# A change to a kernel

A Trainium2 kernel in Tile for eight cores. Each change is traced through the code before it is run; then its result is given, and at the end why.

## The inputs

From the reference program:

~~~python
D_MODEL = 1024
BATCH = 1
SEQ = 1024
DEPTH = 1
D_MIX = D_MODEL
D_CONV = D_MIX // 2
CONV_GROUPS = 8
D_GLA = D_MIX - D_CONV
GLA_HEADS = 4
HEAD_V = D_GLA // GLA_HEADS
HEAD_K = HEAD_V // 2
D_GLA_K = GLA_HEADS * HEAD_K
GATE_RANK = 16
GATE_NORMALIZER = 16.0
CHUNK = 64
D_FF = 2816
CONV_WIDTH = 3
EPS = 1e-6
SPLIT_SIZES = (D_CONV, D_CONV, D_CONV,
               D_GLA_K, D_GLA_K, D_GLA, D_GLA,
               GATE_RANK, GATE_RANK)
D_IN = sum(SPLIT_SIZES)
kernel_name = "hybrid_shortconv_gla_convffn_encoder"
_drawn_inputs = setup_float32
def setup_float32(seed: int = 0) -> dict:
    key = jax.random.key(0)
    ks = jax.random.split(key, 20)
    f32 = jnp.float32
    nrm = lambda k, shape, scale: jax.random.normal(k, shape, f32) * scale
    gain = lambda k, shape: 1.0 + 0.05 * jax.random.normal(k, shape, f32)
    return {
        "x": jax.random.normal(ks[0], (BATCH, SEQ, D_MODEL), f32),
        "norm_mix_pre": gain(ks[1], (DEPTH, D_MODEL)),
        "norm_mix_post": gain(ks[2], (DEPTH, D_MODEL)),
        "norm_ffn_pre": gain(ks[3], (DEPTH, D_MODEL)),
        "norm_ffn_post": gain(ks[4], (DEPTH, D_MODEL)),
        "w_in": nrm(ks[5], (DEPTH, D_MODEL, D_IN), D_MODEL ** -0.5),
        "conv_a": nrm(ks[6], (DEPTH, CONV_WIDTH, D_CONV), CONV_WIDTH ** -0.5),
        "gate_up_fwd": nrm(ks[7], (DEPTH, GATE_RANK, D_GLA_K), GATE_RANK ** -0.5),
        "gate_bias_fwd": nrm(ks[8], (DEPTH, D_GLA_K), 0.1),
        "gate_up_bwd": nrm(ks[9], (DEPTH, GATE_RANK, D_GLA_K), GATE_RANK ** -0.5),
        "gate_bias_bwd": nrm(ks[10], (DEPTH, D_GLA_K), 0.1),
        "gla_head_norm": gain(ks[11], (DEPTH, HEAD_V)),
        "w_out": nrm(ks[12], (DEPTH, D_MIX, D_MODEL), D_MIX ** -0.5),
        "w_up": nrm(ks[13], (DEPTH, D_MODEL, 2 * D_FF), D_MODEL ** -0.5),
        "conv_ffn": nrm(ks[14], (DEPTH, CONV_WIDTH, 2 * D_FF), CONV_WIDTH ** -0.5),
        "w_down": nrm(ks[15], (DEPTH, D_FF, D_MODEL), D_FF ** -0.5),
    }
def setup_float32(seed=0):
    import zlib
    import numpy as np
    out = dict(_drawn_inputs(seed))
    spreads = {}
    factors = {'gate_bias_fwd': 4.621, 'gate_bias_bwd': 4.306}
    for name, (base, spread) in spreads.items():
        noise = np.random.default_rng([zlib.crc32(name.encode()), seed]).standard_normal(out[name].shape)
        drawn = base * np.exp(spread * noise) if base else spread * noise
        out[name] = jnp.asarray(drawn.astype(out[name].dtype))
    for name, factor in factors.items():
        out[name] = (out[name] * factor).astype(out[name].dtype)
    return out
def setup_inputs():
    return {k: jnp.asarray(v).astype(jnp.bfloat16) for k, v in setup_float32(0).items()}
~~~

## The kernel

This version passes the check below. Parts that the changes do not touch are left out, as marked.

~~~python
import math
import concourse.bass as bass
from concourse import mybir
from concourse.libnrt import (
    TRN2_NUM_CORES_PER_NODE,
    PhysicalAddress,
    get_dma_mask_from_physical,
    logical_to_physical_core_id,
)
from concourse.kernels.custom_comms.operand import DstId, remote_transfer
BF = mybir.dt.bfloat16
F32 = mybir.dt.float32
ACT = mybir.ActivationFunctionType
OP = mybir.AluOpType
ET = mybir.EngineType
P = 128
T = 1024
D = 1024
KT = 8
DFF = 2816
HF = DFF // 2
NF = HF // P
EPS = 1e-6
OWN = 130
OWX = 132
def input_shard_spec():
    return {
        "gate_up_fwd": (None, None, ("core_a", "core_b")),
        "gate_up_bwd": (None, None, ("core_a", "core_b")),
        "gate_bias_fwd": (None, ("core_a", "core_b")),
        "gate_bias_bwd": (None, ("core_a", "core_b")),
    }
class Peers:
    def __init__(self, arm):
        self.r = arm.logical % 8
        self.base = arm.logical - self.r
        self.par = arm.node_id_4 & 1
        self.me = arm.pa.phys
    def phys(self, r):
        return logical_to_physical_core_id(self.base + r, self.par, trn_type="TRN2")
    def mask(self, r):
        return get_dma_mask_from_physical(self.me, self.phys(r))
    def mask_from(self, a, b):
        return get_dma_mask_from_physical(self.phys(a), self.phys(b))
    def send(self, r, mask, sem, src, dst):
        pa = PhysicalAddress.from_phys(self.phys(r))
        return remote_transfer(
            dst_ids=[DstId(rid=pa.rid, pnc=pa.pnc)],
            dma_engine_mask=mask,
            remote_sem=sem.sem,
            src=src,
            dst=dst,
        )
    def spread(self, n=2):
        taken, masks = 0, {}
        order = sorted(range(8), key=lambda d: bin(self.mask(d)).count("1"))
        for d in order:
            free = self.mask(d) & ~taken
            mine = [e for e in range(16) if free >> e & 1][:n]
            assert len(mine) == n
            masks[d] = sum(1 << e for e in mine)
            taken |= masks[d]
        return masks
def kernel(tc, ins, outs):
    nc = tc.nc
# ... lines 66 to 76 left out
    with contextlib.ExitStack() as st:
# ... lines 78 to 84 left out
        def ps(shape, dt=F32):
            return psum.tile(shape, dt, tag="ps", name="ps")
        mst = contextlib.ExitStack()
        mix = mst.enter_context(tc.sbuf_pool(name="mix", bufs=1))
        def after(inst, other):
            tc.add_manual_dep(
                inst.ins, other.ins.name,
                mybir.DependencyInfo(mybir.DependencyClass.Sync, mybir.DependencyReason.DATA),
                reason="bounded prefetch",
            )
        xts = [mix.tile([P, D], BF, tag="xt", bufs=8, name="xt") for _ in range(8)]
        xw = act.tile([P, D], BF, name="xw")
        prowA = const.tile([10, P], BF, name="prowA")
        wr = mix.tile([P, KT, 224], BF, tag="wr", name="wr")
        w_in_k = w_in.rearrange("(k p) c -> p k c", p=P)
        for i in range(8):
            nc.sync.dma_start(out=xts[i][:], in_=x[i * P:(i + 1) * P, :])
            if i == 0:
                nc.sync.dma_start(out=prowA[0:8, :], in_=ins["norm_mix_pre"][0].rearrange("(k p) -> k p", p=P))
            if i == 1:
                nc.sync.dma_start(out=wr[:, :, 0:64], in_=w_in_k[:, :, bass.ds(pid * 64 + 2048, 64)])
                nc.sync.dma_start(out=wr[:, :, 64:96], in_=w_in_k[:, :, 3072:3104])
        nc.sync.dma_start(out=wr[:, :, 160:224], in_=w_in_k[:, :, bass.ds(head * 64 + 1792, 64)])
        nc.sync.dma_start(out=wr[:, :, 96:160], in_=w_in_k[:, :, bass.ds(head * 64 + 1536, 64)])
        nc.sync.dma_start(out=xw[:], in_=x[bass.ds(pid * P, P), :])
        nc.scalar.preload_act_table_set("natural_log_exp_and_others")
        warm = mix.tile([P, D], BF, tag="junk", bufs=1, name="junk")
        nc.vector.memset(warm[:], 0.0)
        wps = ps([P, 512])
        for _ in range(4):
            nc.tensor.matmul(wps[:], warm[:, 0:P], warm[:, 0:512], start=True, stop=True)
        ident = const.tile([P, P], BF, name="ident")
        nc.gpsimd.memset(ident[:], 1.0)
        nc.gpsimd.affine_select(
            out=ident[:], in_=ident[:], pattern=[[1, P]], compare_op=OP.is_equal,
            fill=0.0, base=0, channel_multiplier=-1,
        )
        prow = const.tile([102, P], BF, name="prow")
        gup = const.tile([32, P], BF, name="gup")
        nc.gpsimd.memset(gup[:], 0.0)
        gp = nc.gpsimd
        gp.dma_start(out=prowA[8:9, 0:64], in_=ins["gate_bias_fwd"][0:1, :])
        gp.dma_start(out=prowA[8:9, 64:128], in_=ins["gate_bias_bwd"][0:1, :])
        gp.dma_start(out=gup[0:16, 0:64], in_=ins["gate_up_fwd"][0])
        gp.dma_start(out=gup[16:32, 64:128], in_=ins["gate_up_bwd"][0])
        gp.dma_start(out=prowA[9:10, :], in_=ins["gla_head_norm"][0:1, :])
        w2 = wts.tile([P, KT, 2048], BF, tag="wbig", name="w2")
        cf = ins["conv_ffn"][0]
        rows = [
            (66, 78, ins["conv_a"][0].rearrange("t (k p) -> (t k) p", p=P)),
            (78, 86, ins["norm_mix_post"][0].rearrange("(k p) -> k p", p=P)),
            (86, 94, ins["norm_ffn_pre"][0].rearrange("(k p) -> k p", p=P)),
            (94, 102, ins["norm_ffn_post"][0].rearrange("(k p) -> k p", p=P)),
        ]
        for t in range(3):
            rows.append((11 * t, 11 + 11 * t, cf[t, bass.ds(u * HF, HF)].rearrange("(k p) -> k p", p=P)))
            rows.append((33 + 11 * t, 44 + 11 * t, cf[t, bass.ds(u * HF + DFF, HF)].rearrange("(k p) -> k p", p=P)))
        for c0, s0 in ((0, 512), (512, 1024), (1024, 0), (1536, 2560)):
            for hh in range(2):
                nc.sync.dma_start(
                    out=w2[:, :, c0 + 256 * hh:c0 + 256 * hh + 256],
                    in_=w_in_k[:, :, s0 + 256 * hh:s0 + 256 * hh + 256],
                )
                for a, b, src in rows[:2]:
                    nc.sync.dma_start(out=prow[a:b, :], in_=src)
                rows = rows[2:]
        dgp = const.tile([P, KT, P], BF, name="dgp")
        wo = wts.tile([P, KT, D], BF, tag="wmid", name="wo")
        wo_v = w_out.rearrange("(k p) c -> p k c", p=P)
        pieces = []
        for k2 in range(8):
            pieces.append(nc.sync.dma_start(out=wo[:, k2:k2 + 1, :], in_=wo_v[:, k2:k2 + 1, :]))
        wug = wts.tile([P, KT, HF], BF, name="wug")
        wuv = wts.tile([P, KT, HF], BF, name="wuv")
        w_up_k = w_up.rearrange("(k p) c -> p k c", p=P)
        def bounded(inst, n=3):
            after(inst, pieces[-n])
            pieces.append(inst)
        held = []
        for c0 in range(0, HF, 256):
            n = min(256, HF - c0)
            for wt, o0 in ((wug, 0), (wuv, DFF)):
                d_ = nc.sync.dma_start(out=wt[:, :, c0:c0 + n], in_=w_up_k[:, :, bass.ds(u * HF + (o0 + c0), n)])
                bounded(d_)
                if len(pieces) == 9:
                    held.append(d_)
        ones_d = const.tile([P, P], BF, name="ones_d")
        nc.vector.memset(ones_d[:], 1.0 / D)
        ones_e = const.tile([P, P], BF, name="ones_e")
        nc.vector.memset(ones_e[:], 1.0 / P)
        sgn = const.tile([P, 2], F32, name="sgn")
        nc.vector.memset(sgn[0:64, 0:1], 1.0 / 16)
        nc.vector.memset(sgn[64:128, 0:1], -1.0 / 16)
        nc.vector.memset(sgn[0:64, 1:2], -1.0 / 16)
        nc.vector.memset(sgn[64:128, 1:2], 1.0 / 16)
        epsc = const.tile([P, 1], F32, name="epsc")
        nc.vector.memset(epsc[:], EPS)
        mhalf = const.tile([P, 2], F32, name="mhalf")
        nc.vector.memset(mhalf[:], -0.5)
        lnq = const.tile([P, 1], F32, name="lnq")
        nc.vector.memset(lnq[:], math.log(0.125))
        g_pre_t = const.tile([P, 8], F32, name="g_pre_t")
        g_pre = g_pre_t[:]
        pB = const.tile([P, 2], F32, name="pB")
        bias = pB[:, 0:1]
        hnorm = pB[:, 1:2]
        def gpre():
            ptp = ps([P, 8], BF)
            nc.tensor.transpose(ptp[:], prowA[0:8, :], ident[0:8, 0:8])
            nc.vector.tensor_copy(g_pre_t[:], ptp[:])
        def biases():
            ptb = ps([P, 10], BF)
            nc.tensor.transpose(ptb[:], prowA[:], ident[0:10, 0:10])
            nc.vector.tensor_copy(pB[:], ptb[:, 8:10])
        def rsqrt(dst, src, eps, tmp=None):
            t_ = dst if tmp is None else tmp
            nc.scalar.activation(t_, src, ACT.Ln, bias=epsc[:] if eps else 0.0)
            nc.scalar.activation(dst, t_, ACT.Exp, scale=-0.5)
        o_got = act.tile([P, 4, OWN], BF, name="o_got")
        h2 = act.tile([P, KT, OWN], BF, name="h2")
        g_got = act.tile([P, NF, P], BF, name="g_got")
# ... lines 206 to 210 left out
        def arms():
            return tc.SwitchCoreId([ET.Pool], n=TRN2_NUM_CORES_PER_NODE)
        wa = wts.tile([P, KT, 224], BF, name="wa")
        def wv():
            nc.vector.tensor_tensor(
                wa[:, :, 0:96], wr[:, :, 0:96], g_pre.unsqueeze(2).broadcast_to([P, KT, 96]), OP.mult)
        def wqk():
            nc.gpsimd.tensor_tensor(
                wa[:, :, 96:224], wr[:, :, 96:224], g_pre.unsqueeze(2).broadcast_to([P, KT, 128]), OP.mult)
        dup = const.tile([P, 2, 2, 64], BF, name="dup")
        for a in range(2):
            nc.gpsimd.tensor_copy(dup[:, a, :, :], ident[:, 64 * a:64 * a + 64].unsqueeze(1).broadcast_to([P, 2, 64]))
        xT = act.tile([P, KT, T + 4], BF, tag="xT", name="xT")
        nc.vector.memset(xT[:, :, 0:2], 0.0)
        nc.vector.memset(xT[:, :, T + 2:T + 4], 0.0)
        ms = const.tile([P, 9], F32, name="ms")
        rs = const.tile([P, 9], F32, name="rs")
        rs2 = const.tile([P, 8], F32, name="rs2")
        vtok = mix.tile([P, 8, 64], BF, name="vtok")
        lrT = mix.tile([32, T + 1], BF, name="lrT")
        nc.vector.memset(lrT[:, 0:1], 0.0)
        X = mix.tile([P, T], F32, name="X")
        Xc = X[:].rearrange("p (c t) -> p c t", t=P)
        q_in = mix.tile([P, T], BF, name="q_in")
        k_in = mix.tile([P, T], BF, name="k_in")
        ktok = mix.tile([P, 8, P], BF, name="ktok")
        lnx = const.tile([P, 9], F32, name="lnx")
# ... lines 238 to 242 left out
        def stats(i, eng=nc.scalar):
            src = xts[i] if i < 8 else xw
            vec = eng is nc.vector
            junk = mix.tile([P, D], BF, tag="junkv" if vec and i < 8 else "junk", bufs=1, name="junk")
            if vec:
                nc.vector.scalar_tensor_tensor(junk[:], src[:], 1.0 / D, src[:], OP.mult, OP.mult, accum_out=ms[:, i:i + 1])
            else:
                nc.scalar.activation(junk[:], src[:], ACT.Square, scale=1.0 / 32, accum_out=ms[:, i:i + 1])
        def roots(i, n=1):
            rsqrt(rs[:, i:i + n], ms[:, i:i + n], EPS, tmp=lnx[:, i:i + n])
        def rootp(i):
            nc.gpsimd.tensor_scalar(lnx[:, i:i + 2], ms[:, i:i + 2], EPS, 0.0, OP.add, OP.add)
            nc.gpsimd.tensor_tensor(rs[:, i:i + 2], lnx[:, i:i + 2], mhalf[:], OP.pow)
        def root2(i):
            nc.gpsimd.tensor_tensor(rs2[:, i:i + 2], rs[:, i:i + 2], rs[:, i:i + 2], OP.mult)
        def transp(i):
            xt = xts[i]
            tp = ps([P, KT, P], BF)
            for k in range(KT):
                nc.tensor.transpose(tp[:, k, :], xt[:, k * P:(k + 1) * P], ident[:])
            nc.vector.tensor_copy(xT[:, :, 2 + i * P:2 + (i + 1) * P], tp[:])
        def vlm(i):
            if i % 2 == 0:
                vt_ = ps([P, 192 + P])
                vls[i] = vls[i + 1] = vt_[:, 0:192].rearrange("p (a c) -> p a c", a=2)
                grs[i] = grs[i + 1] = vt_[:, 192:192 + P]
            vl = vls[i][:, i % 2, :]
            for k in range(KT):
                nc.tensor.matmul(vl, xT[:, k, 2 + i * P:2 + (i + 1) * P], wa[:, k, 0:96], start=k == 0, stop=k == KT - 1)
        def gram(i):
            for k in range(KT):
                xc = xT[:, k, 2 + i * P:2 + (i + 1) * P]
                nc.tensor.matmul(grs[i], xc, xc, start=k == 0, stop=k == KT - 1)
        def gdiag(i):
            gd = mix.tile([P, P], BF, tag="gd", bufs=2, name="gd")
            nc.vector.scalar_tensor_tensor(gd[:], grs[i], 1.0 / D, ident[:], OP.mult, OP.mult, accum_out=ms[:, i:i + 1])
        def lrt_(i):
            lrt = mix.tile([P, 32], BF, tag="lrt", bufs=3, name="lrt")
            nc.scalar.activation(lrt[:], vls[i][:, i % 2, 64:96], ACT.Copy, scale=rs[:, i:i + 1])
            lrts[i] = lrt
        def vt(i):
            nc.vector.tensor_tensor(
                vtok[:, i:i + 2, :], vls[i][:, :, 0:64], rs2[:, i:i + 2].unsqueeze(2).broadcast_to([P, 2, 64]), OP.mult)
        def lrm(i):
            hf = i // 4
            if i % 4 == 0:
                lrps[hf] = ps([32, 512], BF)
            nc.tensor.transpose(lrps[hf][:, (i % 4) * P:(i % 4 + 1) * P], lrts[i][:], ident[:])
            if i % 4 == 3:
                nc.scalar.copy(lrT[:, 1 + hf * 512:1 + (hf + 1) * 512], lrps[hf][:])
        kqp, kqs = [None] * 2, [None] * 2
        def kqm(hf, k0, k1):
            if k0 == 0:
                kqp[hf] = ps([P, 512])
            for k in range(k0, k1):
                nc.tensor.matmul(
                    kqp[hf][:], wa[:, k, 96:224],
                    xT[:, k, 2 + hf * 512:2 + (hf + 1) * 512], start=k == 0, stop=k == KT - 1)
        def kqc(hf):
            kqs[hf] = mix.tile([P, 512], BF, tag="kqs", bufs=2, name="kqs")
            nc.scalar.copy(kqs[hf][:], kqp[hf][:])
        def kqd(hf):
            for a in (1, 0):
                qk[2 * hf + a] = ps([P, 512])
                nc.tensor.matmul(qk[2 * hf + a][:], dup[:, a, :, :].rearrange("p d f -> p (d f)"), kqs[hf][:], start=True, stop=True)
        pres = [None] * 2
        eqk = [None] * 2
        def prem(hf):
            pre = ps([P, 512])
            nc.tensor.matmul(pre[0:64, :], gup[:, 0:64], lrT[:, 1 + hf * 512:513 + hf * 512], start=True, stop=True)
            nc.tensor.matmul(pre[64:128, :], gup[:, 64:128], lrT[:, hf * 512:512 + hf * 512], start=True, stop=True)
            pres[hf] = pre
        abs_, mns = [None] * 2, [None] * 2
        def gate_abs(hf):
            ab = mix.tile([P, 512], F32, tag="ab", bufs=2, name="ab")
            nc.scalar.activation(ab[:], pres[hf][:], ACT.Abs, bias=bias)
            abs_[hf] = ab
        def gate_ex(hf):
            nc.scalar.activation(abs_[hf][:], abs_[hf][:], ACT.Exp, scale=-1.0)
        def gate_ln(hf):
            nc.scalar.activation(abs_[hf][:], abs_[hf][:], ACT.Ln, bias=1.0)
        def gate_min(hf):
            mn = mix.tile([P, 512], F32, tag="mn", bufs=2, name="mn")
            nc.vector.tensor_scalar(mn[:], pres[hf][:], bias, 0.0, OP.add, OP.min)
            mns[hf] = mn
        def gate_scan(hf):
            sl = slice(hf * 512, (hf + 1) * 512)
            mn = mns[hf]
            nc.vector.tensor_tensor_scan(
                X[:, sl], mn[:], abs_[hf][:], 0.0 if hf == 0 else X[:, 511:512], OP.add, OP.subtract)
        def gate_dd(hf):
            dd = mns[hf][:].rearrange("p (c t) -> p c t", t=P)
            nc.vector.tensor_tensor(
                dd, Xc[:, 4 * hf:4 * hf + 4, :],
                Xc[:, 4 * hf:4 * hf + 4, 64:65].broadcast_to([P, 4, P]), OP.subtract,
            )
        eks, eqs = [None] * 2, [None] * 2
        def gate_ek(hf):
            eks[hf] = mix.tile([P, 512], BF, tag="ee", bufs=4, name="ek")
            nc.scalar.activation(eks[hf][:], mns[hf][:], ACT.Exp, scale=sgn[:, 1:2])
        def gate_eq(hf):
            eqs[hf] = mix.tile([P, 512], BF, tag="ee", bufs=4, name="eq")
            nc.scalar.activation(eqs[hf][:], mns[hf][:], ACT.Exp, scale=sgn[:, 0:1], bias=lnq[:])
        def kscaled(hf):
            sl = slice(hf * 512, (hf + 1) * 512)
            nc.vector.tensor_tensor(k_in[:, sl], qk[2 * hf + 1][:], eks[hf][:], OP.mult)
        def qscaled(hf):
            sl = slice(hf * 512, (hf + 1) * 512)
            nc.vector.tensor_tensor(q_in[:, sl], qk[2 * hf][:], eqs[hf][:], OP.mult)
        def ktm(hf):
            kt = ps([P, 4, P], BF)
            for c in range(4):
                nc.tensor.transpose(kt[:, c, :], k_in[:, (4 * hf + c) * P:(4 * hf + c + 1) * P], ident[:])
            nc.scalar.copy(ktok[:, 4 * hf:4 * hf + 4, :], kt[:])
        am = mix.tile([P, 2, 8, P], BF, tag="wr", name="am")
        scs = {}
        def scm(hf, d):
            sc = ps([P, 4, P])
            for c in range(4):
                cs = slice((4 * hf + c) * P, (4 * hf + c + 1) * P)
                nc.tensor.matmul(sc[:, c, :], k_in[64 * d:64 * d + 64, cs], q_in[64 * d:64 * d + 64, cs], start=True, stop=True)
            scs[hf, d] = sc
        def amc(hf, d):
            dst = am[:, d, 4 * hf:4 * hf + 4, :]
            if d == 0 or hf == 0:
                nc.scalar.copy(dst, scs[hf, d][:])
            else:
                nc.vector.tensor_copy(dst, scs[hf, d][:])
            sg = 1 if d == 0 else -1
            nc.gpsimd.affine_select(
                out=dst, in_=dst, pattern=[[0, 4], [sg, P]], compare_op=OP.is_ge,
                fill=0.0, base=0, channel_multiplier=-sg,
            )
        hO = act.tile([P, KT, OWX], BF, name="hO")
        xo = act.tile([P, KT, OWX], BF, name="xo")
        ms0 = const.tile([P, OWN], F32, name="ms0")
        emr = const.tile([P, OWN], BF, name="emr")
        rown = const.tile([P, OWX], F32, name="rown")
        def own_x():
            nc.gpsimd.tensor_copy(xo[:], xT[:, :, bass.ds(pid * P, OWX)])
            sq = mix.tile([P, KT, OWX], BF, tag="junk", bufs=1, name="junk")
            nc.vector.tensor_tensor(sq[:], xo[:], xo[:], OP.mult)
            nc.gpsimd.tensor_tensor(hO[:], xo[:], g_pre.unsqueeze(2).broadcast_to([P, KT, OWX]), OP.mult)
            return sq
        def own_ms(sq):
            msp = ps([P, OWX])
            for k in range(KT):
                nc.tensor.matmul(msp[:], ones_d[:], sq[:, k, :], start=k == 0, stop=k == KT - 1)
            return msp
        def own_ln(msp):
            nc.scalar.activation(rown[:], msp[:], ACT.Ln, bias=epsc[:])
        def own_exp(msp):
            nc.scalar.activation(rown[:], rown[:], ACT.Exp, scale=-0.5)
            nc.scalar.activation(ms0[:], msp[:, 1:131], ACT.Identity, bias=epsc[:])
        def own_scale():
            nc.gpsimd.tensor_tensor(hO[:], hO[:], rown[:].unsqueeze(1).broadcast_to([P, KT, OWX]), OP.mult)
            nc.gpsimd.tensor_scalar(emr[:], ms0[:], EPS, 0.0, OP.mult, OP.add)
        arg = const.tile([P, 2, 8], F32, name="arg")
        fac = const.tile([P, 2, 8], F32, name="fac")
        dec = const.tile([P, 8], F32, name="dec")
        kvs = mix.tile([P, 8, 64], F32, tag="ab", bufs=2, name="ab")
        sp = mix.tile([P, 8, 64], BF, name="sp")
        osb = mix.tile([P, 8, OWN], BF, tag="junkv", bufs=1, name="junk")[0:64, :, :]
        def args():
            nc.gpsimd.tensor_tensor(arg[0:64, 0, 1:8], Xc[0:64, 1:8, 64], Xc[0:64, 0:7, 127], OP.subtract)
            nc.gpsimd.tensor_tensor(arg[64:128, 0, 0:7], Xc[64:128, 0:7, 64], Xc[64:128, 1:8, 0], OP.subtract)
            nc.gpsimd.tensor_tensor(arg[0:64, 1, :], Xc[0:64, :, 127], Xc[0:64, :, 64], OP.subtract)
            nc.gpsimd.tensor_tensor(arg[64:128, 1, ::-1], Xc[64:128, :, 0], Xc[64:128, :, 64], OP.subtract)
        def facs():
            nc.scalar.activation(fac[:], arg[:], ACT.Exp, scale=sgn[:, 0:1])
        def decs():
            nc.gpsimd.tensor_tensor(dec[0:64, :], fac[0:64, 0, :], fac[0:64, 1, :], OP.mult)
            nc.gpsimd.tensor_tensor(dec[64:128, :], fac[64:128, 0, ::-1], fac[64:128, 1, :], OP.mult)
        kvh = []
        def kvm(hf):
            if hf == 0:
                kvh.append(ps([P, 8, 64]))
            kv = kvh[0]
            for c in range(4 * hf, 4 * hf + 4):
                nc.tensor.matmul(kv[0:64, c, :], ktok[:, c, 0:64], vtok[:, c, :], start=True, stop=True)
                nc.tensor.matmul(kv[64:128, 7 - c, :], ktok[:, c, 64:128], vtok[:, c, :], start=True, stop=True)
        def states(fills):
            kv = kvh[0]
            nc.vector.tensor_tensor(kvs[:], kv[:], fac[:, 1, :].unsqueeze(2).broadcast_to([P, 8, 64]), OP.mult)
            for n in range(1, 7):
                nc.vector.scalar_tensor_tensor(kvs[:, n, :], kvs[:, n - 1, :], dec[:, n:n + 1], kvs[:, n, :], OP.mult, OP.add)
                if n < 5:
                    spc(n - 1)
                fills[n]()
            nc.vector.tensor_tensor(
                sp[0:64, 5:8, :], kvs[0:64, 4:7, :], fac[0:64, 0, 5:8].unsqueeze(2).broadcast_to([64, 3, 64]), OP.mult)
            nc.vector.tensor_tensor(
                sp[64:128, 0:3, :], kvs[64:128, 6:3:-1, :], fac[64:128, 0, 0:3].unsqueeze(2).broadcast_to([64, 3, 64]), OP.mult)
        def spc(n):
            nc.scalar.mul(sp[0:64, n + 1, :], kvs[0:64, n, :], fac[0:64, 0, n + 1:n + 2])
            nc.scalar.mul(sp[64:128, 6 - n, :], kvs[64:128, n, :], fac[64:128, 0, 6 - n:7 - n])
        ops_ = [None] * 2
        def om(hf):
            op = ps([64, 4, P])
            for c in range(4):
                cc_ = 4 * hf + c
                nc.tensor.matmul(op[:, c, :], vtok[:, cc_, :], am[:, 0, cc_, :], start=c == 0, stop=False, skip_group_check=True)
                nc.tensor.matmul(op[:, c, :], vtok[:, cc_, :], am[:, 1, cc_, :], start=False, stop=False, skip_group_check=True)
            ops_[hf] = op
        def oi(hf):
            op = ops_[hf]
            for c in range(4):
                cc_ = 4 * hf + c
                cs = slice(cc_ * P, (cc_ + 1) * P)
                nc.tensor.matmul(op[:, c, :], sp[:, cc_, :], q_in[:, cs], start=False, stop=True, skip_group_check=True)
        def oc(hf):
            op, oth = ops_[hf], ops_[1 - hf]
            if hf == 0:
                cp = nc.scalar.copy
                cp(osb[0:64, 0:4, 1:129], op[:])
                cp(osb[0:64, 1:4, 0], op[:, 0:3, 127])
                cp(osb[0:64, 0:3, 129], op[:, 1:4, 0])
                cp(osb[0:64, 3, 129:130], oth[:, 0, 0:1])
            else:
                cp = nc.vector.tensor_copy
                cp(osb[0:64, 4:8, 1:129], op[:])
                cp(osb[0:64, 5:8, 0], op[:, 0:3, 127])
                cp(osb[0:64, 4:7, 129], op[:, 1:4, 0])
                return cp(osb[0:64, 4, 0:1], oth[:, 3, 127:128])
        yT = act.tile([P, KT, OWN], BF, name="yT")
        cv = act.tile([P, 4, 3, OWX], BF, name="cv")
        mcv = act.tile([P, 4, OWX], BF, name="mcv")
        dg = act.tile([P, 3, 4, P], BF, name="dg")
        sgo = act.tile([P, 4, OWN], BF, name="sgo")
        pT = const.tile([P, 102], F32, name="pT")
        pgs = [None] * 2
        egs = [None] * 2
        def params():
            ptp2 = ps([P, 102], BF)
            nc.tensor.transpose(ptp2[:], prow[:], ident[0:102, 0:102])
            nc.vector.tensor_copy(pT[:], ptp2[:])
        def convm(j):
            pj = ps([P, 3, OWX])
            for a in range(3):
                c0 = 512 * a + j * P
                for k in range(KT):
                    nc.tensor.matmul(pj[:, a, :], w2[:, k, c0:c0 + P], hO[:, k, :], start=k == 0, stop=k == KT - 1)
            nc.scalar.copy(cv[:, j, :, :], pj[:])
            nc.gpsimd.tensor_tensor(mcv[:, j, :], cv[:, j, 0, :], cv[:, j, 1, :], OP.mult)
        def diag(j, n):
            for t in range(3):
                nc.gpsimd.tensor_tensor(
                    dg[:, t, j:j + n, :], ident[:].unsqueeze(1).broadcast_to([P, n, P]),
                    pT[:, 66 + 4 * t + j:66 + 4 * t + j + n].unsqueeze(2).broadcast_to([P, n, P]), OP.mult)
        def convt(j, n):
            yp = ps([P, n, OWN])
            for jj in range(n):
                for t in range(3):
                    nc.tensor.matmul(yp[:, jj, :], dg[:, t, j + jj, :], mcv[:, j + jj, t:t + OWN], start=t == 0, stop=t == 2)
            nc.vector.tensor_tensor(yT[:, j:j + n, :], yp[:], cv[:, j:j + n, 2, 1:131], OP.mult)
        def gom(j2):
            pg = ps([P, 2, OWN])
            for jj in range(2):
                c0 = 1536 + (2 * j2 + jj) * P
                for k in range(KT):
                    nc.tensor.matmul(pg[:, jj, :], w2[:, k, c0:c0 + P], hO[:, k, 1:131], start=k == 0, stop=k == KT - 1)
            pgs[j2] = pg
        def goa(j2):
            eg = work.tile([P, 2, OWN], F32, tag="eg", bufs=2, name="eg")
            nc.scalar.activation(eg[:], pgs[j2][:], ACT.Abs)
            nc.scalar.activation(eg[:], eg[:], ACT.Exp, scale=-1.0)
            nc.scalar.activation(eg[:], eg[:], ACT.Ln, bias=1.0)
            egs[j2] = eg
        def gob(j2):
            eg, pg = egs[j2], pgs[j2]
            nc.vector.scalar_tensor_tensor(eg[:], pg[:], 0.0, eg[:], OP.min, OP.subtract)
            nc.scalar.activation(eg[:], eg[:], ACT.Exp)
        def goc(j2):
            nc.vector.scalar_tensor_tensor(sgo[:, 2 * j2:2 * j2 + 2, :], egs[j2][:], hnorm, pgs[j2][:], OP.mult, OP.mult)
        def warmup(n):
            wt_ = ps([P, 512])
            for _ in range(n):
                nc.tensor.matmul(wt_[:], ident[:], w2[:, 0, 0:512], start=True, stop=True)
        V, A = nc.vector, nc.scalar
        with tc.manual_schedule(engines={ET.PE, ET.Activation, ET.DVE, ET.Pool}):
            nc.gpsimd.memset(arg[:], 0.0)
            nc.gpsimd.memset(sp[:], 0.0)
            nc.gpsimd.memset(osb[0:64, 0, 0:1], 0.0)
            nc.gpsimd.memset(osb[0:64, 7, OWN - 1:OWN], 0.0)
            transp(0)
            gpre()
# ... lines 529 to 552 left out
            wqk()
            vt(0)
            transp(5)
            vlm(4)
# ... lines 557 to 562 left out
            gdiag(5)
            vt(2)
            lrm(2)
            lrm(3)
            roots(4, 2)
            transp(7)
            vlm(6)
            biases()
            prem(0)
            lrt_(4)
            lrt_(5)
            kqm(0, 0, 2)
            roots(6, 2)
            vlm(7)
            root2(4)
            sq = own_x()
            root2(6)
            lrm(4)
            lrm(5)
            gate_abs(0)
            kqm(0, 2, 4)
            lrt_(6)
            lrt_(7)
            gate_ex(0)
            gate_min(0)
            lrm(6)
            lrm(7)
            msp = own_ms(sq)
            own_ln(msp)
            gate_ln(0)
            gate_scan(0)
            kqm(0, 4, 6)
            prem(1)
            gate_abs(1)
            own_exp(msp)
            own_scale()
            gate_ex(1)
            kqm(0, 6, 8)
            kqm(1, 0, 8)
            gate_ln(1)
            gate_min(1)
            gate_dd(0)
            gate_scan(1)
            kqc(0)
            gate_ek(0)
            kqc(1)
            gate_eq(0)
            kqd(0)
            kqd(1)
            gate_dd(1)
            args()
            facs()
            gate_ek(1)
            gate_eq(1)
            decs()
            kscaled(0)
            vt(4)
            vt(6)
            kscaled(1)
            qscaled(0)
            qscaled(1)
            params()
            gom(0)
            gom(1)
            ktm(0)
            ktm(1)
            scm(0, 0)
            scm(0, 1)
            kvm(0)
            kvm(1)
            amc(0, 0)
            amc(0, 1)
            scm(1, 0)
            scm(1, 1)
            g_post, g_ffn = pT[:, 78:86], pT[:, 86:94]
            ones_x = const.tile([P, KT, P], BF, name="ones_x")
            ones_z = const.tile([P, KT, P], BF, name="ones_z")
            gpf = const.tile([P, KT], F32, name="gpf")
            xog = act.tile([P, KT, OWN], BF, name="xog")
            side = []
            for m in range(KT):
                side.append((ones_x[:, m, :], ones_d[:], g_post[:, m:m + 1], 2.0))
                side.append((ones_z[:, m, :], ones_d[:], g_post[:, m:m + 1], g_post[:, m:m + 1]))
            def fill(n, eng=nc.vector):
                for _ in range(min(n, len(side))):
                    dst, src, a, b = side.pop(0)
                    eng.tensor_scalar(dst, src, a, b, OP.mult, OP.mult)
            def xogp(a, b):
                for m in range(a, b):
                    nc.gpsimd.tensor_scalar(xog[:, m, :], xo[:, m, 1:131], g_ffn[:, m:m + 1], 0.0, OP.mult, OP.add)
            nop = lambda: None
            states({1: lambda: amc(1, 0), 2: lambda: amc(1, 1), 3: nop, 4: nop, 5: nop, 6: nop})
            fill(8)
            nc.gpsimd.tensor_tensor(gpf[:], g_post, g_ffn, OP.mult)
            diag(0, 2)
            convm(0)
            om(0)
            om(1)
            goa(0)
            oi(0)
            oi(1)
            oc(0)
            oc_last = oc(1)
            after(held[0], oc_last)
            xogp(0, 2)
            for arm in arms():
                pe = Peers(arm)
                masks = pe.spread()
                hh, uu = pe.r // 2, pe.r % 2
                cc.remote_dma_fused([
                    pe.send(d, masks[d], s_o, osb[0:64, d, :], o_got[64 * uu:64 * uu + 64, hh, :]) for d in range(8)
                ])
            goa(1)
            convm(1)
            diag(2, 2)
            gob(0)
            gob(1)
            goc(0)
            goc(1)
            fill(8)
            convm(2)
            convt(0, 2)
            convm(3)
            zps = [ps([P, 3, OWN]) for _ in range(3)]
            grp = ((0, 3), (3, 3), (6, 2))
            def zm(g, ks):
                g0, gn = grp[g]
                for m in range(gn):
                    for k in ks:
                        nc.tensor.matmul(
                            zps[g][:, m, :], wo[:, k, (g0 + m) * P:(g0 + m + 1) * P], yT[:, k, :],
                            start=m == 0 and k == 0, stop=k == KT - 1, skip_group_check=True)
            cc.wait_inc(s_o, 16, acquire=[o_got[:]])
            osq = act.tile([P, 4, OWN], BF, name="osq")
            og = act.tile([P, 4, OWN], BF, name="og")
            rh = act.tile([P, 4, OWN], BF, name="rh")
            osq_i = nc.vector.tensor_tensor(osq[:], o_got[:], o_got[:], OP.mult)
            pms = []
            for j2 in range(2):
                pm = ps([P, 2, OWN])
                for jj in range(2):
                    nc.tensor.matmul(pm[:, jj, :], ones_e[:], osq[:, 2 * j2 + jj, :], start=True, stop=False)
                    nc.tensor.matmul(pm[:, jj, :], ones_e[:], emr[:], start=False, stop=True)
                pms.append(pm)
            convt(2, 1)
            nc.vector.tensor_tensor(og[:], o_got[:], sgo[:], OP.mult)
            for j2 in range(2):
                lt = work.tile([P, 2, OWN], F32, tag="eg", bufs=2, name="eg")
                rsqrt(rh[:, 2 * j2:2 * j2 + 2, :], pms[j2][:], 0.0, tmp=lt[:])
            for g in range(3):
                zm(g, (0, 1))
            convt(3, 1)
            for k in (2, 3):
                for g in range(3):
                    zm(g, (k,))
            for j2 in range(2):
                nc.vector.tensor_tensor(
                    yT[:, 4 + 2 * j2:6 + 2 * j2, :], og[:, 2 * j2:2 * j2 + 2, :], rh[:, 2 * j2:2 * j2 + 2, :], OP.mult)
            xogp(2, KT)
        mst.close()
        ffn = st.enter_context(tc.sbuf_pool(name="ffn", bufs=1, reuse_waits="tile"))
        zg = ffn.tile([P, KT, OWN], BF, name="zg")
        zf = ffn.tile([P, KT, OWN], BF, name="zf")
        zq = ffn.tile([P, KT, OWN], BF, name="zq")
        zb = ffn.tile([P, KT, OWN], BF, name="zb")
        xz = ffn.tile([P, NF * P], BF, tag="gb", name="gb")[:, 0:KT * OWN].rearrange("p (k t) -> p k t", k=KT)
        with tc.manual_schedule(engines={ET.PE, ET.Activation, ET.DVE, ET.Pool}):
            s1, s2, s3 = ps([P, OWN]), ps([P, OWN]), ps([P, OWN])
            sums = {1: (s1, zq, lambda m: ones_d[:]), 2: (s2, xz, lambda m: ones_x[:, m, :]), 3: (s3, zq, lambda m: ones_z[:, m, :])}
            def sm(a, g):
                dst, src, w_ = sums[a]
                g0, gn = grp[g]
                for m in range(g0, g0 + gn):
                    nc.tensor.matmul(dst[:], w_(m), src[:, m, :], start=m == 0, stop=m == KT - 1)
            for g, (g0, gn) in enumerate(grp):
                zm(g, (4, 5, 6, 7))
                gs = slice(g0, g0 + gn)
                if g == 2:
                    nc.scalar.activation(zq[:, gs, :], zps[g][:, 0:gn, :], ACT.Square)
                nc.scalar.copy(zb[:, gs, :], zps[g][:, 0:gn, :])
                if g < 2:
                    nc.vector.tensor_tensor(zq[:, gs, :], zb[:, gs, :], zb[:, gs, :], OP.mult)
                nc.vector.tensor_tensor(xz[:, gs, :], zb[:, gs, :], xo[:, gs, 1:131], OP.mult)
                nc.gpsimd.tensor_tensor(zf[:, gs, :], zb[:, gs, :], gpf[:, gs].unsqueeze(2).broadcast_to([P, gn, OWN]), OP.mult)
            for g in range(3):
                sm(1, g)
            for g in range(3):
# ... lines 750 to 752 left out
            dz = const.tile([P, OWN], F32, name="dz")
            dzb = const.tile([P, OWN], BF, name="dzb")
            lnz = const.tile([P, OWN], F32, name="lnz")
            rzb = const.tile([P, OWN], BF, name="rzb")
            s0 = const.tile([P, OWN], F32, name="s0")
            nc.scalar.activation(lnz[:], s1[:], ACT.Ln, bias=epsc[:])
            nc.scalar.activation(dzb[:], lnz[:], ACT.Exp, scale=0.5)
            nc.scalar.activation(dz[:], lnz[:], ACT.Exp, scale=0.5)
            nc.vector.scalar_tensor_tensor(s0[:], s1[:], EPS, ms0[:], OP.add, OP.mult)
            nc.vector.tensor_tensor(s0[:], s0[:], s3[:], OP.add)
            s4 = const.tile([P, OWN], F32, name="s4")
            xs = ffn.tile([P, NF * P], BF, tag="ga", name="ga")[:, 0:KT * OWN].rearrange("p (k t) -> p k t", k=KT)
            def zstep(eng, a, b, add):
                if add:
                    eng.tensor_tensor(zf[:, a:b, :], zf[:, a:b, :], xs[:, a:b, :], OP.add)
                else:
                    eng.tensor_tensor(xs[:, a:b, :], xog[:, a:b, :], dzb[:].unsqueeze(1).broadcast_to([P, b - a, OWN]), OP.mult)
            zstep(nc.gpsimd, 0, 2, False)
# ... lines 771 to 773 left out
            zstep(nc.vector, 2, 5, True)
            nc.vector.tensor_tensor(s0[:], s0[:], s4[:], OP.add)
            rx = const.tile([P, OWN], BF, name="rx")
            lnr = const.tile([P, OWN], F32, name="lnr")
            rsqrt(rx[:], s0[:], 0.0, tmp=lnr[:])
            nc.scalar.activation(rzb[:], lnz[:], ACT.Exp, scale=-0.5)
            warmup(6)
            zstep(nc.vector, 5, 8, True)
            h2o = ffn.tile([P, KT, OWN], BF, name="h2o")
# ... lines 783 to 793 left out
        x2 = ffn.tile([P, KT, P], BF, name="x2")
        x2t = ffn.tile([P, D], BF, name="x2t")
        all_a = ffn.tile([P, 4, D], BF, name="all_a")
        all_b = ffn.tile([P, 4, D], BF, name="all_b")
# ... lines 798 to 801 left out
        wda = wts.tile([P, 16, D], BF, tag="wbig", name="wda")
        wdb = wts.tile([P, 6, D], BF, tag="wmid", name="wdb")
        def wd(k):
            return wda[:, k, :] if k < 16 else wdb[:, k - 16, :]
        for k in range(2 * NF):
            first = u * HF + k * P if k < NF else HF - u * HF + (k - NF) * P
            d_ = nc.sync.dma_start(out=wd(k), in_=w_down[bass.ds(first, P), :])
            bounded(d_, 4)
            if k == 0:
                after(d_, zg_last)
        g_own = ffn.tile([P, NF * P], BF, tag="ga", name="ga")[:].rearrange("p (k t) -> p k t", k=NF)
        g_oth = ffn.tile([P, NF * P], BF, tag="gb", name="gb")[:].rearrange("p (k t) -> p k t", k=NF)
        ups = {}
        def up_own(i, half):
            wt = (wug, wuv)[half]
            up = ps([P, 2, OWN])
            for k in range(KT):
                nc.tensor.matmul(up[:, 0, :], wt[:, k, i * P:(i + 1) * P], h2o[:, k, :], start=k == 0, stop=k == KT - 1, skip_group_check=True)
            ups[i, half] = up
        def up_peer(i, half):
            wt = (wug, wuv)[half]
            up = ups[i, half]
            for k in range(KT):
                nc.tensor.matmul(up[:, 1, :], wt[:, k, i * P:(i + 1) * P], h2[:, k, :], start=k == 0, stop=k == KT - 1, skip_group_check=True)
# ... lines 826 to 832 left out
        for m in range(KT):
            nc.tensor.transpose(xp[:, m * P:(m + 1) * P], x2[:, m, :], ident[:])
        nc.vector.tensor_tensor(x2t[:], xp[:], xw[:], OP.add)
        for i in range(NF):
            us = []
            for half in range(2):
# ... lines 839 to 844 left out
                cu = ffn.tile([P, 2, P], F32, tag="cu%d" % half, bufs=2, name="cu")
                nc.scalar.activation(cu[:], up[:, :, 1:129], ACT.Copy, scale=w[1])
                if half == 1 and i < 8:
                    cw = ffn.tile([P, 2, P], BF, tag="cw", bufs=2, name="cw")
                    nc.scalar.activation(cw[:], up[:, :, 0:128], ACT.Copy, scale=w[0])
                else:
                    cw = None
                    nc.vector.scalar_tensor_tensor(cu[:], up[:, :, 0:128], w[0], cu[:], OP.mult, OP.add)
                nc.vector.scalar_tensor_tensor(cu[:], up[:, :, 2:130], w[2], cu[:], OP.mult, OP.add)
                us.append(cu)
            if cw is not None:
                nc.gpsimd.tensor_tensor(us[1][:], us[1][:], cw[:], OP.add)
            sg_ = ffn.tile([P, 2, P], F32, tag="sg", bufs=2, name="sg")
            silu_last = nc.scalar.activation(sg_[:], us[0][:], ACT.Silu)
            pool_ = nc.vector if i == NF - 1 else nc.gpsimd
            g_last = pool_.tensor_tensor(g_oth[:, i, :], sg_[:, 1, :], us[1][:, 1, :], OP.mult)
            pool_.tensor_tensor(g_own[:, i, :], sg_[:, 0, :], us[1][:, 0, :], OP.mult)
# ... lines 862 to 877 left out
        r2 = const.tile([P, 2], F32, name="r2")
        fin = ffn.tile([P, D], BF, name="fin")
        yb = ffn.tile([P, 2, KT, 64], BF, name="yb")
        ysq = ffn.tile([P, 2, KT, 64], BF, name="ysq")
        yr = ffn.tile([P, 512], BF, name="yr")
        alls = (all_a, all_b)
        def down(h, k0, k1):
            for k in range(k0, k1):
                src = (g_own[:, k, 64 * h:64 * h + 64] if k < NF else g_got[:, k - NF, 64 * h:64 * h + 64])
                for m in range(KT):
                    nc.tensor.matmul(
                        y2[h][m // 4][:, m % 4, :], wd(k)[:, m * P:(m + 1) * P], src,
                        start=k == 0 and m % 4 == 0, stop=k == 2 * NF - 1, skip_group_check=True)
        def evac(h):
            nc.vector.tensor_copy(yb[:, h, 0:4, :], y2[h][0][:])
            nc.scalar.activation(ysq[:, h, 4:8, :], y2[h][1][:], ACT.Square)
            nc.vector.tensor_copy(yb[:, h, 4:8, :], y2[h][1][:])
            nc.scalar.activation(ysq[:, h, 0:4, :], y2[h][0][:], ACT.Square)
        def turn(h):
            rows = slice(64 * h, 64 * h + 64)
            st[h] = ps([P, 1])
            tpp[h] = [ps([P, 512]) for _ in range(2)]
            for m in range(4):
                nc.tensor.matmul(tpp[h][0][rows, m * P:(m + 1) * P], yb[:, h, m, :], dgp[:, m, :], start=True, stop=True)
            for m in (4, 5, 6, 7, 0, 1, 2, 3):
                nc.tensor.matmul(st[h][rows, :], ysq[:, h, m, :], ones_d[:, 0:1], start=m == 4, stop=m == 3)
            for m in range(4, KT):
                nc.tensor.matmul(tpp[h][1][rows, (m - 4) * P:(m - 3) * P], yb[:, h, m, :], dgp[:, m, :], start=True, stop=True)
        def last(h):
            rows = slice(64 * h, 64 * h + 64)
            rsqrt1_ = r2[rows, 0:1]
            nc.scalar.activation(r2[rows, 1:2], st[h][rows, :], ACT.Ln, bias=epsc[rows, :])
            nc.scalar.activation(rsqrt1_, r2[rows, 1:2], ACT.Exp, scale=-0.5)
            nc.scalar.activation(yr[rows, :], tpp[h][1][rows, :], ACT.Copy, scale=rsqrt1_)
            nc.vector.scalar_tensor_tensor(fin[rows, 0:512], tpp[h][0][rows, :], rsqrt1_, x2t[rows, 0:512], OP.mult, OP.add)
            nc.vector.tensor_tensor(fin[rows, 512:1024], yr[rows, :], x2t[rows, 512:1024], OP.add)
        def give(h):
            rows = slice(64 * h, 64 * h + 64)
            for arm in arms():
                pe = Peers(arm)
                if pe.r != 0:
                    q = pe.r % 2
                    cc.remote_dma_fused([
                        pe.send(0, pe.mask(0), s_f[2 * h + q], fin[rows, :], alls[h][64 * q:64 * q + 64, pe.r // 2, :])
                    ])
                elif h == 0:
                    cc.wait_entry_barrier(synchronizes=[])
        ov = out.rearrange("(j q h t) f -> h q t j f", j=4, q=2, h=2)
        def store(h):
            nc.sync.dma_start(out=ov[h, 0, :, 0, :], in_=fin[64 * h:64 * h + 64, :])
            for q in range(2):
                for arm in arms():
                    pe = Peers(arm)
                    if pe.r == 0:
                        n = sum(bin(pe.mask_from(a, 0)).count("1") for a in range(q, 8, 2) if a)
                        cc.wait_inc(s_f[2 * h + q], n, acquire=[alls[h][64 * q:64 * q + 64, :, :]])
                j0 = 1 - q
                nc.sync.dma_start(out=ov[h, q, :, j0:4, :], in_=alls[h][64 * q:64 * q + 64, j0:4, :])
        with tc.manual_schedule(engines={ET.PE, ET.Activation, ET.DVE}):
            down(0, 0, NF)
# ... lines 938 to 952 left out
~~~

## The check

Each version is built for the chip and then run in the instruction-level simulator with its race detector on. The run must end, and the outputs must be finite and agree with the reference within bounds. A version can fail by a data race, a semaphore race, a deadlock, NaN or inf, wrong values, a read of memory that it has not written, or a refusal by the build. The simulator fills memory that was never written with NaN and refuses most reads of bytes that still belong to an earlier tile. Tile gives a tile its slot at its first write; tiles of one tag take their slots in the order in which the code first writes them, while other ready work may be reordered; a deadlock over slots is found when the kernel is built.

## Change 1, to the kernel above

~~~diff
--- before.py
+++ after.py
@@ -139,15 +139,11 @@
         for t in range(3):
             rows.append((11 * t, 11 + 11 * t, cf[t, bass.ds(u * HF, HF)].rearrange("(k p) -> k p", p=P)))
             rows.append((33 + 11 * t, 44 + 11 * t, cf[t, bass.ds(u * HF + DFF, HF)].rearrange("(k p) -> k p", p=P)))
-        for c0, s0 in ((0, 512), (512, 1024), (1024, 0), (1536, 2560)):
-            for hh in range(2):
-                nc.sync.dma_start(
-                    out=w2[:, :, c0 + 256 * hh:c0 + 256 * hh + 256],
-                    in_=w_in_k[:, :, s0 + 256 * hh:s0 + 256 * hh + 256],
-                )
-                for a, b, src in rows[:2]:
-                    nc.sync.dma_start(out=prow[a:b, :], in_=src)
-                rows = rows[2:]
+        for c0, s0 in ((1536, 2560), (1792, 2816), (0, 512), (512, 1024), (1024, 0), (256, 768), (768, 1280), (1280, 256)):
+            nc.sync.dma_start(out=w2[:, :, c0:c0 + 256], in_=w_in_k[:, :, s0:s0 + 256])
+            for a, b, src in rows[:2]:
+                nc.sync.dma_start(out=prow[a:b, :], in_=src)
+            rows = rows[2:]
         dgp = const.tile([P, KT, P], BF, name="dgp")
         wo = wts.tile([P, KT, D], BF, tag="wmid", name="wo")
         wo_v = w_out.rearrange("(k p) c -> p k c", p=P)
@@ -393,10 +389,10 @@
             nc.scalar.activation(rown[:], msp[:], ACT.Ln, bias=epsc[:])
         def own_exp(msp):
             nc.scalar.activation(rown[:], rown[:], ACT.Exp, scale=-0.5)
+        def own_m(msp):
             nc.scalar.activation(ms0[:], msp[:, 1:131], ACT.Identity, bias=epsc[:])
         def own_scale():
             nc.gpsimd.tensor_tensor(hO[:], hO[:], rown[:].unsqueeze(1).broadcast_to([P, KT, OWX]), OP.mult)
-            nc.gpsimd.tensor_scalar(emr[:], ms0[:], EPS, 0.0, OP.mult, OP.add)
         arg = const.tile([P, 2, 8], F32, name="arg")
         fac = const.tile([P, 2, 8], F32, name="fac")
         dec = const.tile([P, 8], F32, name="dec")
@@ -451,19 +447,16 @@
                 cs = slice(cc_ * P, (cc_ + 1) * P)
                 nc.tensor.matmul(op[:, c, :], sp[:, cc_, :], q_in[:, cs], start=False, stop=True, skip_group_check=True)
         def oc(hf):
-            op, oth = ops_[hf], ops_[1 - hf]
+            op = ops_[hf]
             if hf == 0:
                 cp = nc.scalar.copy
                 cp(osb[0:64, 0:4, 1:129], op[:])
-                cp(osb[0:64, 1:4, 0], op[:, 0:3, 127])
-                cp(osb[0:64, 0:3, 129], op[:, 1:4, 0])
-                cp(osb[0:64, 3, 129:130], oth[:, 0, 0:1])
-            else:
-                cp = nc.vector.tensor_copy
-                cp(osb[0:64, 4:8, 1:129], op[:])
-                cp(osb[0:64, 5:8, 0], op[:, 0:3, 127])
-                cp(osb[0:64, 4:7, 129], op[:, 1:4, 0])
-                return cp(osb[0:64, 4, 0:1], oth[:, 3, 127:128])
+                cp(osb[0:64, 1:5, 0], op[:, :, 127])
+                return cp(osb[0:64, 0:3, 129], op[:, 1:4, 0])
+            cp = nc.vector.tensor_copy
+            cp(osb[0:64, 4:8, 1:129], op[:])
+            cp(osb[0:64, 5:8, 0], op[:, 0:3, 127])
+            return cp(osb[0:64, 3:7, 129], op[:, :, 0])
         yT = act.tile([P, KT, OWN], BF, name="yT")
         cv = act.tile([P, 4, 3, OWX], BF, name="cv")
         mcv = act.tile([P, 4, OWX], BF, name="mcv")
@@ -588,18 +581,18 @@
             lrm(6)
             lrm(7)
             msp = own_ms(sq)
-            own_ln(msp)
             gate_ln(0)
             gate_scan(0)
-            kqm(0, 4, 6)
             prem(1)
             gate_abs(1)
+            own_ln(msp)
+            kqm(0, 4, 8)
+            gate_ex(1)
             own_exp(msp)
             own_scale()
-            gate_ex(1)
-            kqm(0, 6, 8)
             kqm(1, 0, 8)
             gate_ln(1)
+            own_m(msp)
             gate_min(1)
             gate_dd(0)
             gate_scan(1)
@@ -611,21 +604,22 @@
             kqd(1)
             gate_dd(1)
             args()
-            facs()
             gate_ek(1)
             gate_eq(1)
+            facs()
             decs()
+            nc.gpsimd.tensor_scalar(emr[:], ms0[:], EPS, 0.0, OP.mult, OP.add)
             kscaled(0)
             vt(4)
-            vt(6)
             kscaled(1)
             qscaled(0)
+            vt(6)
             qscaled(1)
-            params()
             gom(0)
             gom(1)
             ktm(0)
             ktm(1)
+            params()
             scm(0, 0)
             scm(0, 1)
             kvm(0)
@@ -656,6 +650,7 @@
             nc.gpsimd.tensor_tensor(gpf[:], g_post, g_ffn, OP.mult)
             diag(0, 2)
             convm(0)
+            convm(1)
             om(0)
             om(1)
             goa(0)
@@ -664,7 +659,6 @@
             oc(0)
             oc_last = oc(1)
             after(held[0], oc_last)
-            xogp(0, 2)
             for arm in arms():
                 pe = Peers(arm)
                 masks = pe.spread()
@@ -673,7 +667,6 @@
                     pe.send(d, masks[d], s_o, osb[0:64, d, :], o_got[64 * uu:64 * uu + 64, hh, :]) for d in range(8)
                 ])
             goa(1)
-            convm(1)
             diag(2, 2)
             gob(0)
             gob(1)
@@ -718,7 +711,7 @@
             for j2 in range(2):
                 nc.vector.tensor_tensor(
                     yT[:, 4 + 2 * j2:6 + 2 * j2, :], og[:, 2 * j2:2 * j2 + 2, :], rh[:, 2 * j2:2 * j2 + 2, :], OP.mult)
-            xogp(2, KT)
+            xogp(0, KT)
         mst.close()
         ffn = st.enter_context(tc.sbuf_pool(name="ffn", bufs=1, reuse_waits="tile"))
         zg = ffn.tile([P, KT, OWN], BF, name="zg")
~~~

### Trace

1. Hunks in order.
 - The `w2` load loop becomes eight 256-column DMAs in a new order, with the `prow` rows dealt two per trip.
 - `own_exp` loses the `ms0` activation, which becomes `own_m`. `own_scale` loses the `emr` write.
 - `oc` no longer reads the other half's PSUM tile. Edge columns 0 and 129 of `osb` are divided anew.
 - Schedule: `own_ln` moves behind `gate_abs(1)`, the two `kqm(0,...)` calls merge, and `own_m` follows `gate_ln(1)`.
 - `facs` moves behind `gate_eq(1)`, `emr` is written after `decs`, and `vt(6)` and `params` move later.
 - `convm(1)` moves before `om(0)`.
 - `xogp(0, 2)` and `xogp(2, KT)` become one `xogp(0, KT)`.

2. `w2` columns. The old map was 0:512 from 512, 512:1024 from 1024, 1024:1536 from 0, 1536:2048 from 2560. The new trips write 1536 from 2560, 1792 from 2816, 0 from 512, 512 from 1024, 1024 from 0, 256 from 768, 768 from 1280, 1280 from 256. Each offset agrees with the old map (256 from 512+256, 768 from 1024+256, 1280 from 0+256, 1792 from 2560+256). The eight pieces tile 0:2048 once.

3. `prow`. `rows` has 4 entries plus 3 times 2, so 10. Trips 1 to 5 drain two each, and trips 6 to 8 get an empty slice. Rows 0 to 66 and 66 to 102 are all written before `params` transposes them. Nothing in the loop waits on compute, so compute cannot hold the sync queue here.

4. `osb` coverage. Columns 1:129 come from `op0` for chunks 0:4 and from `op1` for 4:8.
 - Column 0 must hold the last token of the previous chunk. `cp(osb[0:64, 1:5, 0], op[:, :, 127])` gives chunks 1, 2, 3, 4 from `op0` chunks 0 to 3, both sides [64, 4]. The old code took chunk 4 from `oth[:, 3, 127:128]`, the same element. Chunks 5:8 come from `op1` chunks 0:3, and chunk 0 from the memset.
 - Column 129: chunks 0:3 from `op0` 1:4. `cp(osb[0:64, 3:7, 129], op[:, :, 0])` gives chunk 3 from `op1` chunk 0 and chunks 4, 5, 6 from 1, 2, 3. Chunk 7 keeps the memset.
 Every element has exactly one writer with the right value. `oc(1)` still returns an instruction, so `after(held[0], oc_last)` has its argument.

5. Could ScalarE and VectorE now collide in PSUM? `oc(0)` reads only `op0` and `oc(1)` only `op1`, each [64, 4, 128] fp32, or 2048 bytes, one bank. The PSUM page of the Trainium skill counts even read against read on one bank and quadrant as a collision. The edit removes both cross reads, so this exposure shrinks. The SBUF writes touch disjoint elements. Any wait from interleaved ranges runs from `oc(0)` to `oc(1)`, with no path back.

6. `ms0` and `emr`. `own_m(msp)` writes `ms0` on ScalarE after `own_exp`. Its bias is the same `epsc`. `emr` is written on Pool from `ms0` after `decs`. `decs` waits on `facs`, and on ScalarE `facs` comes after `own_m`, so no cycle appears. The first reader of `emr`, `emr[:]` in the `pms` matmuls, and the other reader of `ms0`, the `s0` line, come much later. Pool touches SBUF only in this write.

7. `msp` lives longer; can a `ps` slot run out? The pool's `bufs` line is left out; PSUM has 8 banks. From `own_ms` to `own_m` the new `ps` tiles are the one of `prem(1)` and that of `kqm(1, 0, 8)`. Live at that point: the `vls` tiles of 4 and 6, `kqp[0]`, `msp`, `pre1`, `kqp[1]`, six tiles. `pre0` is released by `gate_abs(0)` and `gate_min(0)`, both already written. The ScalarE instructions before `own_m` need `prem(1)` and `own_ms`, both before `kqm(1, ...)` on TensorE. So `own_m` never waits on a matmul that needs its own slot.

8. The `kqm` calls are now (0,2), (2,4), (4,8): k runs 0 to 7 once, start at 0, stop at 7. `prem(1)` falls between them in its own bank, so the first-matmul clearing of one bank, as the PSUM page describes it, does not reach `kqp[0]`. `prem(1)` reads `lrT` columns 512:1025, which the `lrm(7)` copy wrote earlier.

9. `vt(6)` delayed. After `kqd(1)` the live tiles are the two `vls` tiles and four `qk`, six. `gom(0)` and `gom(1)` make eight. `ktm(0)` needs a slot, and `kscaled(0)`, which it needs anyway for `k_in`, frees one. The VectorE list `kscaled(0)`, `vt(4)`, `kscaled(1)`, `qscaled(0)`, `vt(6)`, `qscaled(1)` needs only `kqd`, the exponentials and `rs2`, all issued before `gom`. It drains without `ktm`, so no cycle. `kvm` reads `vtok` 4:8 after `vt(6)` on a tracked dependence.

10. `params` later. The first `pT` readers are the `fill` lines, `gpf`, `diag` and `xogp`, all after it. `amc(0, ...)` and `ktm` do not read `pT`. Its own bank is freed by one VectorE copy that waits only on the transpose.

11. `facs` after `gate_eq(1)`: `arg` is complete from `args()`. The readers of `fac` are `decs`, then `states` and `spc`, all later. The four `ee` buffers hold ek0, eq0, ek1, eq1, with no reuse.

12. `convm(1)` earlier. It reads `hO` and `w2` columns 128, 640 and 1152, each 128 wide, all loaded by queue entries before `held[0]`. So the edge from `held[0]` to `oc_last` cannot block it. Live `ps` tiles: `pgs` two, pj0, pj1, op0, op1, six; the ScalarE copies of the pj tiles precede `goa(0)`. `mcv[:, 1, :]` is written on Pool before the send, and `convt(0, 2)` reads it later. `diag(0, 2)` already made its taps.

13. `xogp(0, KT)`: all eight slices of `xog` are written on Pool before the first block ends. The first printed reader is `zstep(nc.gpsimd, 0, 2, False)` in the second. `xo` and `pT` are in pools that outlive `mst.close()`.

14. Forecast. Nothing was found that alters values or closes a cycle. The riskiest new access is the late read of `msp` in `own_m`, closed by the ScalarE order in which only `prem(1)` and `own_ms` feed the instructions before it. The left-out pool sizes leave some doubt, but the printed lines point to a pass.

Verdict before the run: it passes the check (chance of passing: 91 in 100).

### Result

The version passed the check.

## Why change 1 passed

A near version read memory that it had not written, or went out of bounds:

~~~text
concourse.bass_interp.WorkerFailure: Worker process crashed during simulation: 1 (exit code 1), 2 (exit code 1), 3 (exit code 1), 4 (exit code 1), 5 (exit code 1), 6 (exit code 1), 7 (exit code 1), 8 (exit code 1)
Worker 1 raised RuntimeError: Attempt to read data for sbuf tensor ms0_250 (id: 53) accessed memory that's uninitialized
(The other workers' errors are in this exception's `raised`, and on stderr.)
~~~

From that version to this one:

~~~diff
--- before.py
+++ after.py
@@ -394,5 +394,4 @@
         def own_scale():
             nc.gpsimd.tensor_tensor(hO[:], hO[:], rown[:].unsqueeze(1).broadcast_to([P, KT, OWX]), OP.mult)
-            nc.gpsimd.tensor_scalar(emr[:], ms0[:], EPS, 0.0, OP.mult, OP.add)
         arg = const.tile([P, 2, 8], F32, name="arg")
         fac = const.tile([P, 2, 8], F32, name="fac")
@@ -610,4 +609,5 @@
             facs()
             decs()
+            nc.gpsimd.tensor_scalar(emr[:], ms0[:], EPS, 0.0, OP.mult, OP.add)
             kscaled(0)
             vt(4)
~~~

The place most likely to break is the read of `ms0` that makes `emr`. The change moves `nc.scalar.activation(ms0[:], msp[:, 1:131], ACT.Identity, bias=epsc[:])` out of `own_exp` into `own_m`, which is called only after `gate_ln(1)`, well behind `own_scale()`. In straight code, Tile by itself orders a read after a write only if the code writes the write first: its dependences come from each tile's access history as instructions are traced (how the tool builds them, confirmed by the message).

The near version still had the `emr` line inside `own_scale`. There the read of `ms0` stood before any write of it, so no wait existed and the simulator reported "sbuf tensor ms0_250 ... accessed memory that's uninitialized". The printed difference moves that one line behind `decs()`, after `own_m(msp)` in the code, so Pool waits for the ScalarE write. The kernel before the change was protected by `own_exp(msp)` standing directly before `own_scale()`.

The wait closes no cycle. `decs` already needs `facs`, which follows `own_m` on ScalarE, and the first reader of `emr` is the later matmul with `emr[:]`. `msp` lives longer, but only the `prem(1)` and `kqm(1, 0, 8)` tiles are first written in between. The other moves keep their values: the eight `w2` pieces tile 0:2048, and each edge of `osb` has one writer.

On a chip. No chip run of this version is shown, and a pass in the simulator leaves that open.

The trace in hindsight. The forecast was right, and step 6 decided it by placing the `emr` read after `own_m`; step 14 ranked the `msp` read as riskier than this one. False words:
- Step 8, "`lrT` columns 512:1025, which the `lrm(7)` copy wrote": that copy writes 513:1025; column 512 comes from the `lrm(3)` copy.
- Step 9, "needs only `kqd`, the exponentials and `rs2`": `vt(4)` and `vt(6)` also read the `vlm` results.
- Step 10, "waits only on the transpose": the copy also stands behind `qscaled(1)` on VectorE.
- Step 14, "only `prem(1)` and `own_ms` feed": `gate_abs(0)` needs `prem(0)`, and the `lrT` copies need the `lrm` transposes.

Steps 7, 9 and 12 rested on the left-out PSUM pool size; the pass shows the build found no slot deadlock.

To carry over. When a write is split out of a helper and its call moved later, find every reader of that tile and check that each stands after the new call in the code, because a read written first gets no wait on the write.
